# A change to a kernel

A Trainium2 kernel in raw Bass. Each change is traced through the code before it is run; then its result is given, and at the end why.

## The inputs

From the reference program:

~~~python
D_MODEL = 1024
BATCH = 1
SEQ = 2048
DEPTH = 2
BLOCK = 128
MLA_HEADS = 6
MLA_Q_RANK = 192
MLA_KV_RANK = 128
MLA_NOPE = 64
MLA_ROPE = 32
MLA_V = 64
DIFF_HEADS = 4
DIFF_QK = 32
DIFF_V = 64
SWA_HEADS = 6
SWA_KV_HEADS = 2
SWA_DIM = 64
WINDOW = 128
W_MLA = MLA_HEADS * MLA_V
W_DIFF = DIFF_HEADS * DIFF_V
W_SWA = SWA_HEADS * SWA_DIM
D_MIX = W_MLA + W_DIFF + W_SWA
IN_SIZES = (MLA_Q_RANK, MLA_KV_RANK, MLA_ROPE,
            DIFF_HEADS * 2 * DIFF_QK, DIFF_HEADS * 2 * DIFF_QK, W_DIFF,
            W_SWA, SWA_KV_HEADS * SWA_DIM, SWA_KV_HEADS * SWA_DIM,
            D_MIX)
D_IN = sum(IN_SIZES)
REL_BUCKETS = 32
REL_MAX_DIST = 128
BIAS_HEADS = DIFF_HEADS + SWA_HEADS
ROPE_THETA = 10000.0
DEEPNORM_ALPHA = (2 * DEPTH) ** 0.25
DEEPNORM_BETA = (8 * DEPTH) ** -0.25
kernel_name = "hymba_style_mla_diff_swa_encoder"
_drawn_inputs = setup_inputs
def setup_inputs(seed: int = 0) -> dict:
    key = jax.random.key(seed)
    ks = jax.random.split(key, 14)
    f32 = jnp.float32
    nrm = lambda k, shape, sc: jax.random.normal(k, shape, f32) * sc
    return {
        "x": nrm(ks[0], (BATCH, SEQ, D_MODEL), 1.0),
        "w_in": nrm(ks[1], (DEPTH, D_MODEL, D_IN), D_MODEL ** -0.5),
        "mla_q_norm": 1.0 + nrm(ks[2], (DEPTH, MLA_Q_RANK), 0.02),
        "mla_kv_norm": 1.0 + nrm(ks[3], (DEPTH, MLA_KV_RANK), 0.02),
        "mla_w_uq": nrm(ks[4], (DEPTH, MLA_Q_RANK, MLA_HEADS * (MLA_NOPE + MLA_ROPE)), MLA_Q_RANK ** -0.5),
        "mla_w_ukv": nrm(ks[5], (DEPTH, MLA_KV_RANK, MLA_HEADS * (MLA_NOPE + MLA_V)), MLA_KV_RANK ** -0.5),
        "diff_lambda": nrm(ks[6], (DEPTH, 4, DIFF_QK), 0.1),
        "diff_subln": 1.0 + nrm(ks[7], (DEPTH, DIFF_V), 0.02),
        "swa_sink": nrm(ks[8], (DEPTH, SWA_HEADS), 0.5),
        "rel_bias": nrm(ks[9], (REL_BUCKETS, BIAS_HEADS), 0.3),
        "w_out": nrm(ks[10], (DEPTH, D_MIX, D_MODEL), DEEPNORM_BETA * D_MIX ** -0.5),
        "ln_g": 1.0 + nrm(ks[11], (DEPTH, D_MODEL), 0.02),
        "ln_b": nrm(ks[12], (DEPTH, D_MODEL), 0.02),
    }
def setup_inputs(seed=0):
    import zlib
    import numpy as np
    out = dict(_drawn_inputs(seed))
    spreads = {}
    factors = {'mla_q_norm': 8.0,
     'mla_kv_norm': 8.0,
     'mla_w_uq': 3.834,
     'mla_w_ukv': 3.647,
     'diff_lambda': 8.0,
     'diff_subln': 8.0,
     'swa_sink': 64.0,
     'rel_bias': 4.791}
    for name, (base, spread) in spreads.items():
        noise = np.random.default_rng([zlib.crc32(name.encode()), seed]).standard_normal(out[name].shape)
        drawn = base * np.exp(spread * noise) if base else spread * noise
        out[name] = __import__('jax').numpy.asarray(drawn.astype(out[name].dtype))
    for name, factor in factors.items():
        out[name] = (out[name] * factor).astype(out[name].dtype)
    return out
~~~

## The kernel

This version passes the check below. Parts that the changes do not touch are left out, as marked.

~~~python
import math
from contextlib import ExitStack
import numpy as np
import concourse.bass as bass
from concourse import mybir
ALU = mybir.AluOpType
ACT = mybir.ActivationFunctionType
F32 = mybir.dt.float32
F32R = mybir.dt.float32r
AX = mybir.AxisListType
ds = bass.ds
DEPTH = 2
SEQ = 2048
D = 1024
P = 128
KD = D // P
NB = SEQ // P
CH = 512
NCH = SEQ // CH
MLA_HEADS, Q_RANK, KV_RANK, NOPE, ROPE, DV = 6, 192, 128, 64, 32, 64
DIFF_HEADS, DIFF_QK = 4, 32
SWA_HEADS, SWA_KV, SWA_DIM, WINDOW = 6, 2, 64, 128
GRP = SWA_HEADS // SWA_KV
D_MIX = (MLA_HEADS + DIFF_HEADS + SWA_HEADS) * DV
# ... lines 25 to 31 left out
T_GATE, T_DQ, T_DK, T_SQ, T_SK = 0, 8, 10, 12, 15
N_RAW, N_SPLIT = 8, 8
N_TILES = N_RAW + N_SPLIT
V_HEADS = MLA_HEADS + DIFF_HEADS + SWA_KV
# ... lines 36 to 42 left out
def build(nc, x, w_in, w_lat, w_val, q_norm, kv_norm, w_uq, w_uk, w_uv, lam_vecs, subln, sink, rel_bias,
          w_out, ln_g, ln_b, c_ident, c_rope, c_rope_tok, c_onehot, c_window, c_sides, c_blocks, c_rows,
          c_scales, c_pairs, out):
    dram = lambda name, shape: nc.dram_tensor(name, shape, F32).ap()
# ... lines 47 to 49 left out
    band_f_d = dram("band_f_d", (SWA_HEADS, P, 3 * P))
    side_d = dram("side_d", (DIFF_HEADS, 32, SEQ))
    block_d = dram("block_d", (32, SEQ))
    raw_d = dram("raw_d", (N_RAW, P, SEQ))
    split_d = dram("split_d", (2, N_SPLIT * P, SEQ))
# ... lines 55 to 57 left out
    v_d = dram("v_d", (V_HEADS, P, NB, DV))
    o_d = dram("o_d", (D_MIX, SEQ))
    x1_d = dram("x1_d", (SEQ, D))
    with ExitStack() as top:
        ident = top.enter_context(nc.sbuf_tensor("ident", [P, P], F32))
        ident_r = top.enter_context(nc.sbuf_tensor("ident_r", [P, P], F32R))
        ones = top.enter_context(nc.sbuf_tensor("ones", [P, P], F32))
        psum = top.enter_context(nc.psum_tensor("psum", [P, 8, 512], F32))
        totals = top.enter_context(nc.sbuf_tensor("totals", [P, 2, NB, DIFF_HEADS], F32))
        shared = (nc, top, ident, ident_r, ones, psum)
        for layer in range(DEPTH):
            src = x if layer == 0 else x1_d
            dst = out if layer == DEPTH - 1 else x1_d
            tables = (rel_bias, c_onehot, c_window, c_sides, c_blocks, c_rows, c_scales,
                      rel_d, skew_d, band_f_d) if layer == 0 else None
            with ExitStack() as ahead:
                carry = carried(shared, layer, ahead)
                input_projection(shared, layer, carry, c_ident, src, w_in, w_lat, w_val, q_norm, kv_norm, w_uq, w_uk,
                                 w_uv, c_rope, c_rope_tok, raw_d, split_d, mq_d, mk_d, kr_d, v_d)
# ... lines 77 to 86 stand in the diff
    used = []
    def sem(n):
        used.append(nc.alloc_semaphore(f"{name}_{n}"))
        return used[-1]
# ... lines 91 to 94 left out
    sb = lambda n, shape, dt=F32: ctx.enter_context(nc.sbuf_tensor(f"{name}_{n}", shape, dt))
    two = lambda n: [sem(f"{n}{b}") for b in range(2)]
    return ctx, sb, sem, two
def carried(shared, layer, ahead):
    nc = shared[0]
    sb = lambda n, shape, dt=F32: ahead.enter_context(nc.sbuf_tensor(f"carry{layer}_{n}", shape, dt))
# ... lines 101 to 108 stand in the diff
    latent = [part(weights, n, SEQ) for n in range(6)]
    maps = lambda t, n: part(t, n, 2 * SEQ).rearrange("p (m n) -> p m n", n=SEQ)
    carry = {
        "wl_hi": tokens[0], "wl_lo": tokens[1], "wv_hi": tokens[2], "wv_lo": tokens[3],
        "q_a": latent[0], "k_a": latent[1], "q_b": latent[2], "k_b": latent[3],
        "q_rest": latent[4].rearrange("p (b c n) -> p b c n", b=2, n=CH), "k_rest": latent[5],
        "q_odd": maps(weights, 0), "k_odd": maps(weights, 1),
# ... lines 116 to 123 stand in the diff
        "vecs": sb("vecs", [P, 4, DIFF_QK]),
        "row_max": sb("row_max", [P, 2, SEQ // 2 // P, NCH]),
# ... lines 126 to 132 stand in the diff
        nc.all_engine_barrier()
    ahead.callback(clear)
    return carry, sems
def load_latent_leads(sp, h, q_a, k_a, loaded, mq_d, mk_d, kr_d):
    inc = lambda dst, src: sp.dma_start(dst.bitcast(F32), src).then_inc(loaded, 16)
# ... lines 138 to 140 left out
def load_latent_stack(sp, h, q_a, k_a, q_b, k_b, q_rest, loaded, mq_d, mk_d, kr_d):
    K = NOPE + ROPE
    inc = lambda dst, src: sp.dma_start(dst.bitcast(F32), src).then_inc(loaded, 16)
# ... lines 144 to 153 left out
def input_projection(shared, layer, carry, c_ident, x, w_in, w_lat, w_val, q_norm, kv_norm, w_uq, w_uk, w_uv, c_rope, c_rope_tok,
                     raw_d, split_d, mq_d, mk_d, kr_d, v_d):
    nc, top, ident, ident_r, ones, psum = shared
    ctx, sb, sem, two = stage(shared, f"in{layer}")
    GROUP = 3 * P
    HALF, HB = SEQ // 2, NB // 2
# ... lines 160 to 163 left out
    WSLOTS, SLOTS = 2, 3
# ... lines 165 to 179 left out
    order = []
# ... lines 181 to 205 left out
    carry, carry_sems = carry
    x_lo, x_rows, wl_hi, wl_lo, wv_hi, wv_lo, rot_a, rot_b, uq_hi = (
        carry[n] for n in ("x_lo", "x_rows", "wl_hi", "wl_lo", "wv_hi", "wv_lo", "rot_a", "rot_b", "uq_hi"))
    q_a, k_a, q_b, k_b, q_rest, k_rest, row_max, neg_max, m_rows = (
        carry[n] for n in ("q_a", "k_a", "q_b", "k_b", "q_rest", "k_rest", "row_max", "neg_max", "m_rows"))
    a_loaded, s_loaded, m_loaded, rest_loaded, ones_in_place, swept, maxed, negated, m_turned, m_copied = (
        carry_sems[n] for n in ("a_loaded", "s_loaded", "m_loaded", "rest_loaded", "ones_set", "swept", "maxed",
                                "negated", "m_turned", "m_copied"))
    with ctx:
        x_hi = sb("x_hi", [P, KD, HALF], F32R)
        w_raw = sb("w_raw", [P, WSLOTS, KD, P])
        w_hi = sb("w_hi", [P, WSLOTS, KD, P], F32R)
        w_lo = sb("w_lo", [P, WSLOTS, KD, P], F32R)
# ... lines 219 to 237 left out
        GROUPS = [(wl_hi, wl_lo, w_lat, 0, 0), (wl_hi, wl_lo, w_lat, 1, 1), (wv_hi, wv_lo, w_val, 0, 2),
# ... lines 239 to 260 left out
        ident_loaded, ident_ready, ones_set = sem("ident_loaded"), sem("ident_ready"), sem("ones_set")
# ... lines 262 to 267 left out
        def use_bank(u, rows=slice(0, P)):
# ... lines 269 to 285 left out
        with nc.Block() as block:
            @block.sync
            def _(sp):
# ... lines 289 to 304 left out
                def load_group(n):
                    hi, lo, src, part, piece = GROUPS[n]
                    sp.dma_start(pieces[piece], src[layer, :, PIECE * part:PIECE * (part + 1)]
                                 ).then_inc(piece_loaded[piece], 16)
                def store_latent(c, part):
# ... lines 310 to 314 left out
                    for kind, t in JOB_PARTS[part]:
# ... lines 316 to 322 left out
                        if kind == "turn":
                            sp.wait_ge(rot_lo, 2 * c + t + 1)
                            heads, width, dst = range(4 * t, 4 + 2 * t), ROPE, lambda h: mq_d[h, :, NOPE:, at]
                        else:
                            sp.wait_ge(lat_lo, len(LOWS) * c + low_at[kind, t] + 1)
                            heads, width = range(2 * t, 2 * t + 2), NOPE
                            dst = (lambda h: mq_d[h, :, 0:NOPE, at]) if kind == "query" else (lambda h: mk_d[h, :, :, at])
# ... lines 330 to 337 left out
                def store_tile(g):
# ... lines 339 to 345 left out
                    rows = slice((t - N_RAW) * P, (t - N_RAW + 1) * P)
# ... lines 347 to 414 left out
            def _(pool):
# ... lines 416 to 423 left out
                def turn(c, n):
                    rows = slice(0, P) if n == 0 else slice(0, 2 * ROPE)
# ... lines 426 to 591 left out
            def _(act):
# ... lines 593 to 598 left out
                def latent(c, part):
                    def high(kind, n):
                        s = slot_of["lat", c, kind, n]
                        act.wait_ge(out_stored[s], stored_before["lat", c, kind, n])
                        rows = slice(0, P)
                        if kind == "turn":
                            act.wait_ge(rot_sum, 2 * c + n + 1)
                            if n == 1:
                                rows = slice(0, 2 * ROPE)
                            src = rot_a[rows, :]
                        else:
                            u = c * NU + use_at[kind, n]
                            act.wait_ge(use_psum, u + 1)
                            src = use_bank(u)
# ... lines 613 to 634 left out
                def group(n):
                    hi, lo, src, part, piece = GROUPS[n]
# ... lines 637 to 702 left out
            def _(dve):
# ... lines 704 to 733 left out
                def group(n):
                    hi, lo, src, part, piece = GROUPS[n]
# ... lines 736 to 828 left out
def latent_attention(shared, layer, tables, carry, lam_vecs, split_d, band_d, side_d, block_d,
                     mq_d, mk_d, kr_d, v_d, o_d):
    nc, top, ident, ident_r, ones, psum = shared
    ctx, sb, sem, two = stage(shared, f"mla{layer}")
    K, H = NOPE + ROPE, MLA_HEADS
    HALF = SEQ // 2
    UNITS, STEPS = 2 * H, 2 * H * NB
# ... lines 836 to 841 left out
    carry, carry_sems = carry
    o_out, q_rest, k_rest, row_max, neg_max, m_rows = (
        carry[n] for n in ("o_out", "q_rest", "k_rest", "row_max", "neg_max", "m_rows"))
    o_stored = [carry_sems[f"o_stored{b}"] for b in range(2)]
    swept, maxed, negated, m_turned, m_copied = (
        carry_sems[n] for n in ("swept", "maxed", "negated", "m_turned", "m_copied"))
    with ctx:
        q_a, k_a, q_b, k_b = ([carry[n], sb(n, [P, SEQ], F32R)] for n in ("q_a", "k_a", "q_b", "k_b"))
        v_op = sb("v_op", [P, 2, NB, DV])
# ... lines 851 to 853 left out
        v_loaded = two("v_loaded")
        a_loaded, s_loaded, m_loaded = ([carry_sems[n], sem(f"{n}1")] for n in ("a_loaded", "s_loaded", "m_loaded"))
        scored, exped, pool_added, pv_done, pv_copied, z_psum, o_ready = (
            sem(n) for n in ("scored", "exped", "pool_added", "pv_done", "pv_copied", "z_psum", "o_ready"))
        inverted, dve_added = sem("inverted"), sem("dve_added")
        if tables:
# ... lines 860 to 870 left out
            rows = sb("rows", [32, 2])
# ... lines 872 to 887 left out
        with nc.Block() as block:
            @block.sync
            def _(sp):
# ... lines 891 to 898 left out
                def store(u):
                    h, c = u // 2, u % 2
                    sp.wait_ge(o_ready, u + 1)
                    dst = o_d[h * DV:(h + 1) * DV, c * HALF:(c + 1) * HALF].rearrange("d (a n) -> a d n", n=CH)
# ... lines 903 to 943 left out
                                       carry_sems["loaded"], carry_sems["v_loaded"], split_d, v_d, band_d, side_d, block_d)
# ... lines 945 to 950 left out
            def _(pe):
# ... lines 952 to 966 left out
                def scores(s):
# ... lines 968 to 974 left out
                    keys = slice(kb * P, (kb + 1) * P)
# ... lines 976 to 982 left out
                def rest(s):
# ... lines 984 to 988 left out
                            pe.wait_ge(carry_sems["ones_set"], 2)
                            pe.wait_ge(carry_sems["rest_loaded"], 32)
                    for a in range(2):
                        rows = slice(a * NOPE, a * NOPE + ROPE + 1)
# ... lines 993 to 1043 left out
            def _(act):
# ... lines 1045 to 1059 left out
                for s in range(STEPS + LAG + 1):
# ... lines 1061 to 1080 left out
                    if tables and NB <= s < NB + 4 * DIFF_HEADS + 4 and s % 2 == 0:
                        n = (s - NB) // 2
                        h, at = n // 2, n % 2 * HALF
                        src, dst = (side_b[:, h, :], side_d[h]) if h < DIFF_HEADS else (blocks[:, :], block_d)
# ... lines 1085 to 1181 left out
def diff_attention(shared, layer, carry, split_d, v_d, band_d, side_d, block_d, o_d, totals):
    nc, top, ident, ident_r, ones, psum = shared
    ctx, sb, sem, two = stage(shared, f"diff{layer}")
    H = DIFF_HEADS
    UNITS, GROUPS = H * NB, H * NB // 2
    HALF = SEQ // 2
# ... lines 1188 to 1191 left out
    LOADS = 16 * 14
    carry, carry_sems = carry
    vecs, lam_loaded = carry["vecs"], carry_sems["lam_loaded"]
    with ctx:
        q_op = [carry["q_op"], carry["q_odd"]]
        k_op = [carry["k_op"], carry["k_odd"]]
        v_op = [carry["v_op"], sb("v_op", [P, NB, DV])]
# ... lines 1199 to 1203 left out
        band = [carry["band"], carry["band_odd"]]
# ... lines 1205 to 1211 left out
        loaded, v_loaded = [carry_sems["loaded"], sem("loaded1")], [carry_sems["v_loaded"], sem("v_loaded1")]
        o_stored = two("o_stored")
        lam_chain, dots_ready, dots_exp = (sem(n) for n in ("lam_chain", "dots_ready", "dots_exp"))
        scored, maxed, shifted, exped, summed, inverted, ratio_ready = (
            sem(n) for n in ("scored", "maxed", "shifted", "exped", "summed", "inverted", "ratio_ready"))
        act_scaled, times_ratio, mixed, turn_done, copied, pv_done, odd_out, o_ready = (
            sem(n) for n in ("act_scaled", "times_ratio", "mixed", "turn_done", "copied", "pv_done", "odd_out", "o_ready"))
# ... lines 1219 to 1221 left out
        with nc.Block() as block:
            @block.sync
            def _(sp):
                def load(h):
                    b = h % 2
                    load_diff_head(sp, h, q_op[b], k_op[b], v_op[b], band[b], loaded[b], v_loaded[b], split_d, v_d,
                                   band_d, side_d, block_d)
                def store(h):
                    b, row = h % 2, (MLA_HEADS + h) * DV
                    sp.wait_ge(o_ready, (h + 1) * (NB // 2))
                    sp.dma_start(o_d[row:row + DV, :], o_head[:, b, :]).then_inc(o_stored[b], 16)
                load(1)
                for h in range(H):
# ... lines 1235 to 1240 stand in the diff
            def band_pieces(qb):
                lo_, hi_ = max(qb - 1, 0) * P, min(qb + 2, NB) * P
                cuts = [lo_] + [c for c in range(CH, SEQ, CH) if lo_ < c < hi_] + [hi_]
                return [(a, z, a - (qb - 1) * P) for a, z in zip(cuts, cuts[1:])]
            @block.tensor
            def _(pe):
                def scores(n, m, half):
                    h, qb = n // NB, n % NB
                    b, at = h % 2, slice(qb * P, (qb + 1) * P)
                    if qb == 0 and m == 0 and half == 0:
                        pe.wait_ge(loaded[b], LOADS * (h // 2 + 1))
                        pe.wait_ge(v_loaded[b], 32 * (h // 2 + 1))
                    i = 4 * n + 2 * m + half
                    if i >= SLOTS:
                        pe.wait_ge(exped, i - SLOTS + 1)
                    dst = banks(n, m, half)
                    pieces = [p for p in band_pieces(qb) if p[0] // CH // 2 == half]
                    for c in range(2):
                        mine = [p for p in pieces if p[0] // CH == 2 * half + c]
                        last = nc.tensor.matmul(dst[:, c, :], q_op[b][:, m, at],
# ... lines 1261 to 1267 left out
                    last.then_inc(scored, 1)
# ... lines 1269 to 1309 left out
            def copy_args(n, c):
                dst = turned[:, n // 2 % 2, 4 * c:4 * c + 4, n % 2 * P:(n % 2 + 1) * P]
                return dst, psum[:, TURN, :].rearrange("p (k n) -> p k n", n=P)
            @block.scalar
            def _(act):
                def exp(n, m):
# ... lines 1316 to 1320 left out
                    dst = probs[:, n % DEEP, :] if m == 0 else probs1[:, n % DEEP1, :]
# ... lines 1322 to 1331 left out
                def copy(n, c):
# ... lines 1333 to 1337 left out
                    dst, src = copy_args(n, c)
                    nc.scalar.activation(dst, src, ACT.Copy).then_inc(copied, 1)
                def odd_half(g):
# ... lines 1341 to 1343 left out
                    if g >= 2:
                        act.wait_ge(o_ready, g - 1)
                    nc.scalar.activation(odd[:, g % 2, :], psum[DV:P, PV, 0:2 * P], ACT.Copy).then_inc(odd_out, 1)
                act.wait_ge(dots_ready, 1)
                nc.scalar.activation(dots[:, 2:4], dots[:, 0:2], ACT.Exp).then_inc(dots_exp, 1)
                for n in range(UNITS + DRAIN + 2):
# ... lines 1350 to 1354 left out
                    if 1 <= n <= UNITS:
# ... lines 1356 to 1361 left out
            def _(pool):
                for n in range(UNITS):
# ... lines 1364 to 1369 left out
                    nc.gpsimd.tensor_tensor(probs[:, n % DEEP, 0:HALF], probs[:, n % DEEP, 0:HALF],
                                            probs1[:, n % DEEP1, 0:HALF], ALU.add).then_inc(mixed, 1)
                    nc.gpsimd.tensor_tensor(third, third, ratio[:, n % 2:n % 2 + 1].broadcast_to([P, HALF]), ALU.mult
                                            ).then_inc(times_ratio, 1)
# ... lines 1374 to 1379 stand in the diff
                    dve.wait_ge(scored, 4 * n + 2 * m + half + 1)
                    nc.vector.tensor_reduce(row_max[:, n % 2, m, half:half + 1], banks(n, m, half), AX.XY, ALU.max
                                            ).then_inc(maxed, 1)
                def to_shift(n, m):
                    dve.wait_ge(maxed, 4 * n + 2 * m + 2)
                    if n >= 2:
                        dve.wait_ge(exped, 4 * (n - 2) + 2 * m + 2)
# ... lines 1387 to 1389 left out
                def ratios(n):
                    if not 0 <= n < UNITS:
                        return
                    h, qb = n // NB, n % NB
                    dve.wait_ge(exped, 4 * (n + 1))
                    nc.vector.tensor_reduce(totals[:, :, qb, h], row_sum[:, n % 2, :, :], AX.X, ALU.add
                                            ).then_inc(summed, 1)
                    dve.wait_ge(summed, n + 1)
                    nc.vector.reciprocal(inv1[:, n % 2:n % 2 + 1], totals[:, 1, qb, h:h + 1]).then_inc(inverted, 1)
# ... lines 1399 to 1404 left out
                def copy(n, c):
# ... lines 1406 to 1410 left out
                    dst, src = copy_args(n, c)
                    nc.vector.tensor_copy(dst, src).then_inc(copied, 1)
                def output(g):
# ... lines 1414 to 1419 left out
                    nc.vector.tensor_tensor(o_head[:, h % 2, at:at + 2 * P], psum[0:DV, PV, 0:2 * P],
                                            odd[:, g % 2, :], ALU.add).then_inc(o_ready, 1)
# ... lines 1422 to 1433 left out
                for n in range(UNITS + DRAIN + 2):
                    on = n < UNITS
# ... lines 1436 to 1442 left out
                    if on:
                        maximum(n, 1, 0)
                        maximum(n, 1, 1)
# ... lines 1446 to 1468 stand in the diff
        "gain": sb("gain", [P, 1]),
    }
    names = ["w_loaded", "g_loaded", "o_loaded", "consts"] + [f"o_stored{b}" for b in range(O_ROWS)]
    sems = {n: nc.alloc_semaphore(f"early{layer}_{n}") for n in names}
    def clear():
# ... lines 1474 to 1492 stand in the diff
    o_stored = [shared_sems[f"o_stored{b}"] for b in range(ROWS)]
    with ctx:
        v_op = sb("v_op", [P, SWA_KV, NB, DV])
        band = sb("band", [P, H, 3 * P])
        sinks = sb("sinks", [P, H])
        neg_sinks = sb("neg_sinks", [P, H])
        probs = sb("probs", [P, DEEP, H, 3 * P])
        turned = sb("turned", [P, 2, SWA_KV, 3, GRP * P])
        neg_top = sb("neg_top", [P, 2, H])
        row_sum = sb("row_sum", [P, 2, H])
        sink_gap = sb("sink_gap", [P, 2, H])
# ... lines 1504 to 1517 stand in the diff
        for qb in range(NB):
            first_batch.append(first_batch[-1] + SWA_KV * width(qb))
        def batches(qb):
            return [(first_batch[qb] + g * width(qb) + k, g, k) for g in range(SWA_KV) for k in range(width(qb))]
        def copy_args(qb, i):
            n, g, k = batches(qb)[i]
            return n, turned[:, qb % 2, g, k, :], psum[:, TURN0 + n % 2, 0:GRP * P]
        with nc.Block() as block:
# ... lines 1526 to 1548 stand in the diff
                             ).then_inc(g_loaded, 16)
                for d_, s_ in ((early["pairs"][:, :], c_pairs), (early["gain"][:, :], subln[layer])):
                    sp.dma_start(d_, s_).then_inc(early_consts, 16)
                for qb in range(NB):
                    sp.wait_ge(o_ready, qb + 1)
                    at = slice(qb * P, (qb + 1) * P)
                    for g in range(SWA_KV):
                        row = O0 + g * GRP * DV
                        sp.dma_start(o_d[row:row + GRP * DV, at].rearrange("(h d) n -> d h n", d=DV),
                                     o_rows[g * DV:(g + 1) * DV, qb % ROWS]).then_inc(o_stored[qb % ROWS], 16)
                    if qb == 3:
                        for b in range(2):
                            sp.wait_ge(o_stored[b], 16 * SWA_KV)
# ... lines 1562 to 1568 stand in the diff
                        w = width(qb) * P
                        row = probs[:, qb % DEEP, h, 0:w]
                        nc.gpsimd.tensor_tensor(row, row, inv[:, qb % 2, h:h + 1].broadcast_to([P, w]), ALU.mult
                                                ).then_inc(scaled, 1)
            @block.tensor
            def _(pe):
# ... lines 1575 to 1588 stand in the diff
                    if k == 0:
                        pe.wait_ge(scaled, H * qb + (g + 1) * GRP)
                    if n >= 2:
                        pe.wait_ge(copied[n % 2], n // 2)
                    for r in range(GRP):
                        last = nc.tensor.transpose(psum[:, TURN0 + n % 2, r * P:(r + 1) * P],
                                                   probs[:, qb % DEEP, g * GRP + r, k * P:(k + 1) * P], ident[:, :])
                    last.then_inc(turn_done, 1)
                def pv(qb):
# ... lines 1598 to 1603 stand in the diff
                        for g in range(SWA_KV):
                            last = nc.tensor.matmul(psum[g * DV:(g + 1) * DV, PV, 0:GRP * P], v_op[:, g, k, :],
                                                    turned[:, qb % 2, g, k - a, :], start=(k == a), stop=(k == z - 1))
                    last.then_inc(pv_done, 1)
                def squares():
                    pe.wait_ge(sq_ready, 1)
                    pe.wait_ge(early_consts, 32)
                    for tj in range(2 * (NORM1 - NORM0)):
# ... lines 1612 to 1618 stand in the diff
                            scores(n, i)
                        if 2 <= n < NB + 2 and i < len(batches(n - 2)):
                            turns(n - 2, i)
                        if i == 1 and n >= 3:
# ... lines 1623 to 1626 left out
            def _(act):
                def exp(qb, h):
                    u, w = H * qb + h, width(qb) * P
                    act.wait_ge(topped, u + 1)
                    if h == 0 and qb >= DEEP:
                        act.wait_ge(turn_done, first_batch[qb - DEEP + 1])
                    nc.scalar.activation(probs[:, qb % DEEP, h, 0:w], psum[:, u % RING, 0:w], ACT.Exp,
                                         bias=neg_top[:, qb % 2, h:h + 1], scale=-1.0,
                                         accum_out=row_sum[:, qb % 2, h:h + 1]).then_inc(exped, 1)
                def sink_term(qb):
                    act.wait_ge(gapped, qb + 1)
                    nc.scalar.activation(sink_exp[:, qb % 2, :], sink_gap[:, qb % 2, :], ACT.Exp).then_inc(sink_exped, 1)
                def copy(qb, i):
                    n, dst, src = copy_args(qb, i)
# ... lines 1641 to 1643 left out
                    nc.scalar.activation(dst, src, ACT.Copy).then_inc(copied[0], 1)
                def cast(n):
                    if n == 0:
                        act.wait_ge(scored, H * NB)
                        act.wait_ge(w_loaded, 16 * KD)
# ... lines 1649 to 1673 left out
            def _(dve):
                def tops(qb, h):
                    u, (a, z) = H * qb + h, window(qb)
                    w, off, e = (z - a) * P, (a - qb + 1) * P, qb % 2
                    dve.wait_ge(scored, u + 1)
                    nc.vector.tensor_tensor_reduce(psum[:, u % RING, 0:w], psum[:, u % RING, 0:w],
                                                   band[:, h, off:off + w], -SWA_SCALE, neg_sinks[:, h:h + 1],
                                                   ALU.add, ALU.min, neg_top[:, e, h:h + 1]).then_inc(topped, 1)
                def gaps(qb):
                    dve.wait_ge(topped, H * (qb + 1))
                    nc.vector.tensor_tensor(sink_gap[:, qb % 2, :], sinks[:, :], neg_top[:, qb % 2, :], ALU.add
                                            ).then_inc(gapped, 1)
                def inverses(qb):
                    e = qb % 2
                    dve.wait_ge(exped, H * (qb + 1))
                    dve.wait_ge(sink_exped, qb + 1)
# ... lines 1690 to 1694 left out
                def copy(qb, i):
                    n, dst, src = copy_args(qb, i)
# ... lines 1697 to 1699 left out
                    nc.vector.tensor_copy(dst, src).then_inc(copied[1], 1)
                def output(qb):
                    dve.wait_ge(pv_done, qb + 1)
                    if qb >= ROWS:
# ... lines 1704 to 1710 stand in the diff
                    dve.wait_ge(w_cast, n + 1)
                    k = ORDER[n]
                    nc.vector.tensor_tensor(w_lo[:, k, :], w_raw[:, k, :], w_hi[:, k, :], ALU.subtract).then_inc(w_cut, 1)
                def gate_part(n):
# ... lines 1715 to 1718 left out
                    nc.vector.tensor_tensor(o_in[:, a:z], o_in[:, a:z], gate[:, a:z], ALU.mult).then_inc(part_gated, 1)
                for n in range(NB + 3):
                    if n == NB + 2:
                        for k in range(3, KD):
                            cut(k)
                    for i in range(H):
# ... lines 1725 to 1740 left out
def output_projection(shared, layer, early, x, raw_d, o_d, totals, ln_g, ln_b, dst):
    nc, top, ident, ident_r, ones, psum = shared
    ctx, sb, sem, two = stage(shared, f"out{layer}")
    CO = 2 * P
    NCO, TB = SEQ // CO, CO // P
# ... lines 1746 to 1749 left out
    early, shared_sems = early
    w_hi, w_lo, z_hi, pairs, gain = (early[n] for n in ("w_hi", "w_lo", "z_hi", "pairs", "gain"))
    o_stored = [shared_sems[f"o_stored{b}"] for b in range(O_ROWS)]
    with ctx:
        o_in = [early["o_in"], sb("o_in", [P, KD, CO])]
        gate = [early["gate"], sb("gate", [P, KD, CO])]
        sq = [early["sq"], sb("sq", [P, NT, CO])]
        z_lo = sb("z_lo", [P, 2, KD, CO], F32R)
        eps_sq = sb("eps_sq", [P, NB, DIFF_HEADS])
        mean_sq = sb("mean_sq", [P, 2, NR])
        rms_inv = sb("rms_inv", [P, 2, NR])
        spread = sb("spread", [P, 2, NR, DV])
# ... lines 1762 to 1769 stand in the diff
        rstd = sb("rstd", [P, 2])
        rows_loaded = sem("rows_loaded")
        o_loaded, g_loaded, x_loaded, y_stored = two("o_loaded"), two("g_loaded"), two("x_loaded"), two("y_stored")
        const_ready, gain_ready, part_gated, part_hi, part_lo = (
            sem(n) for n in ("const_ready", "gain_ready", "part_gated", "part_hi", "part_lo"))
        sq_ready, sq_psum, mean_ready, rms_ready, spread_ready, turned, normed = (
            sem(n) for n in ("sq_ready", "sq_psum", "mean_ready", "rms_ready", "spread_ready", "turned", "normed"))
        gated, z_hi_ready, z_lo_ready, y_psum = (sem(n) for n in ("gated", "z_hi_ready", "z_lo_ready", "y_psum"))
        summed, stats_ready, moments_ready, rstd_ready, centred, scaled, shifted = (
            sem(n) for n in ("summed", "stats_ready", "moments_ready", "rstd_ready", "centred", "scaled", "shifted"))
        with nc.Block() as block:
            @block.sync
            def _(sp):
                def load_chunk(c):
                    at = slice(c * CO, (c + 1) * CO)
                    sp.dma_start(o_in[c % 2][:, :, :], o_d[:, at].rearrange("(k p) n -> p k n", p=P)
                                 ).then_inc(o_loaded[c % 2], 16)
                    sp.dma_start(gate[c % 2][:, :, :], raw_d[T_GATE:N_RAW, :, at].rearrange("k p n -> p k n")
                                 ).then_inc(g_loaded[c % 2], 16)
                def load_x(n):
                    sp.dma_start(x_in[:, n % 2, :], x[n * P:(n + 1) * P, :]).then_inc(x_loaded[n % 2], 16)
                def store(n):
                    sp.wait_ge(shifted, n + 1)
                    sp.dma_start(dst[n * P:(n + 1) * P, :], res[:, n % 2, :]).then_inc(y_stored[n % 2], 16)
                load_x(0)
                for b in range(O_ROWS):
                    sp.wait_ge(o_stored[b], 16 * SWA_KV * NB // O_ROWS)
# ... lines 1797 to 2016 left out
    kb, qb = np.arange(NB)[:, None], np.arange(NB)[None, :]
# ... lines 2018 to 2080 left out
~~~

## The check

Each version is built for the chip and then run in the instruction-level simulator with its race detector on. The run must end, and the outputs must be finite and agree with the reference within bounds. A version can fail by a data race, a semaphore race, a deadlock, NaN or inf, wrong values, a read of memory that it has not written, or a refusal by the build. The simulator fills memory that was never written with NaN and refuses most reads of bytes that still belong to an earlier tile.

## Change 1, to the kernel above

~~~diff
--- before.py
+++ after.py
@@ -77,10 +77,10 @@
                 latent_attention(shared, layer, tables, carry, lam_vecs, split_d, band_d, side_d, block_d,
                                  mq_d, mk_d, kr_d, v_d, o_d)
                 diff_attention(shared, layer, carry, split_d, v_d, band_d, side_d, block_d, o_d, totals)
-            with ExitStack() as ahead:
-                early = early_output(shared, layer, ahead)
-                window_attention(shared, layer, early, sink, split_d, v_d, band_f_d, raw_d, w_out, subln, c_pairs, o_d)
-                output_projection(shared, layer, early, src, raw_d, o_d, totals, ln_g, ln_b, dst)
+                with ExitStack() as late:
+                    early = early_output(shared, layer, carry, late)
+                    window_attention(shared, layer, early, sink, split_d, v_d, band_f_d, raw_d, w_out, subln, c_pairs, o_d)
+                    output_projection(shared, layer, early, src, raw_d, o_d, totals, ln_g, ln_b, dst)
 def stage(shared, name):
     nc = shared[0]
     ctx = ExitStack()
@@ -101,8 +101,8 @@
     GROUP = 3 * P
     weights = sb("weights", [P, 4 * KD * GROUP], F32R)
     firsts = sb("firsts", [P, 4 * SEQ], F32R)
-    rows = sb("rows", [P, NB * DV])
-    pair = sb("pair", [P, 2, CH])
+    rows = sb("rows", [P, NB * DV + 2 * CH])
+    pair = rows[:, NB * DV:NB * DV + 2 * CH].rearrange("p (a n) -> p a n", a=2)
     ups = sb("ups", [P, 2 * MLA_HEADS * (NOPE + 2 * ROPE)], F32R)
     part = lambda t, n, size: t[:, n * size:(n + 1) * size]
     tokens = [part(weights, n, KD * GROUP).rearrange("p (k n) -> p k n", n=GROUP) for n in range(4)]
@@ -116,8 +116,15 @@
         "band_odd": weights[:, 4 * SEQ:4 * SEQ + 6 * P].rearrange("p (a n) -> p a n", a=2),
         "x_lo": firsts[:, :].rearrange("p (k n) -> p k n", n=SEQ // 2),
         "q_op": maps(firsts, 0), "k_op": maps(firsts, 1),
-        "x_rows": rows[:, :], "v_op": rows[:, :].rearrange("p (b d) -> p b d", d=DV),
-        "rot_a": pair[:, 0, :], "rot_b": pair[:, 1, :], "o_out": pair[:, :, :],
+        "x_rows": rows[:, 0:NB * DV], "v_op": rows[:, 0:NB * DV].rearrange("p (b d) -> p b d", d=DV),
+        "o_in": rows[:, :].rearrange("p (k n) -> p k n", n=2 * P),
+        "rot_a": pair[:, 0, :], "rot_b": pair[:, 1, :], "o_out": pair,
+        "queries": weights[:, :].rearrange("p (c h n) -> p c h n", c=NCH, n=CH),
+        "keys": part(firsts, 0, 2 * SEQ).rearrange("p (h n) -> p h n", n=SEQ),
+        "keys_lo": part(firsts, 1, 2 * SEQ).rearrange("p (h n) -> p h n", n=SEQ),
+        "w_hi": weights[:, 0:KD * D].rearrange("p (k n) -> p k n", n=D),
+        "z_hi": weights[:, KD * D:KD * D + 4 * KD * P].rearrange("p (b k n) -> p b k n", b=2, n=2 * P),
+        "w_lo": firsts[:, :].rearrange("p (k n) -> p k n", n=D),
         "uq_hi": ups[:, :].rearrange("p (b n) -> p b n", b=2),
         "band": ups[:, 0:6 * P].rearrange("p (a n) -> p a n", a=2),
         "m_rows": ups[0:SEQ // 2 // P, 6 * P:8 * P].rearrange("p (b n) -> p b n", b=2),
@@ -126,7 +133,7 @@
         "neg_max": sb("neg_max", [P, 2, SEQ // 2 // P]),
     }
     names = ["loaded", "v_loaded", "lam_loaded", "o_stored0", "o_stored1", "a_loaded", "s_loaded", "m_loaded",
-             "rest_loaded", "ones_set", "swept", "maxed", "negated", "m_turned", "m_copied"]
+             "rest_loaded", "ones_set", "swept", "maxed", "negated", "m_turned", "m_copied", "keys_loaded", "q_loaded", "zeroed"]
     sems = {n: nc.alloc_semaphore(f"carry{layer}_{n}") for n in names}
     def clear():
         nc.clear_and_free_semaphores(list(sems.values()))
@@ -1235,6 +1242,21 @@
                     store(h)
                     if h + 2 < H:
                         load(h + 2)
+                    if h == H - 2:
+                        for part in range(2):
+                            rows = slice((T_SK - T_DQ) * P, (T_SK - T_DQ) * P + SWA_KV * SWA_DIM)
+                            src = split_d[part, rows, :].rearrange("(g d) n -> d g n", d=SWA_DIM)
+                            if part == 0:
+                                for r in range(2):
+                                    sp.dma_start(carry["keys"][r * SWA_DIM:(r + 1) * SWA_DIM].bitcast(F32), src
+                                                 ).then_inc(carry_sems["keys_loaded"], 16)
+                            else:
+                                sp.dma_start(carry["keys_lo"][0:SWA_DIM].bitcast(F32), src
+                                             ).then_inc(carry_sems["keys_loaded"], 16)
+                            rows = slice((T_SQ - T_DQ) * P, (T_SQ - T_DQ) * P + SWA_HEADS * SWA_DIM)
+                            sp.dma_start(carry["queries"][part * SWA_DIM:(part + 1) * SWA_DIM, NCH - 1].bitcast(F32),
+                                         split_d[part, rows, 0:CH].rearrange("(h d) n -> d h n", d=SWA_DIM)
+                                         ).then_inc(carry_sems["q_loaded"], 16)
                 for b in range(2):
                     sp.wait_ge(carry_sems[f"o_stored{b}"], 16 * 2 * MLA_HEADS)
                     sp.wait_ge(o_stored[b], 16 * H // 2)
@@ -1374,6 +1396,9 @@
                     pool.wait_ge(times_ratio, 2 * n + 2)
                     nc.gpsimd.tensor_tensor(probs[:, n % DEEP, HALF:SEQ], probs[:, n % DEEP, HALF:SEQ], third, ALU.add
                                             ).then_inc(mixed, 1)
+                pool.wait_ge(o_ready, (H - 1) * (NB // 2))
+                pool.wait_ge(mixed, 2 * UNITS)
+                nc.gpsimd.memset(carry["keys_lo"][SWA_DIM:P].bitcast(F32), 0.0).then_inc(carry_sems["zeroed"], 1)
             @block.vector
             def _(dve):
                 def maximum(n, m, half):
@@ -1446,23 +1471,15 @@
                         to_shift(n, 1)
                     if n % 2:
                         output((n - 5) // 2)
-def early_output(shared, layer, ahead):
+def early_output(shared, layer, carry, ahead):
     nc = shared[0]
     CO = 2 * P
     NT = DIFF_HEADS * DV // P
     sb = lambda n, shape, dt=F32: ahead.enter_context(nc.sbuf_tensor(f"early{layer}_{n}", shape, dt))
-    queries = sb("queries", [P, SWA_HEADS * SEQ], F32R)
-    keys = sb("keys", [P, 2 * SWA_KV * SEQ], F32R)
-    early = {
-        "q_op": queries[:, :].rearrange("p (h n) -> p h n", n=SEQ),
-        "k_op": keys[:, 0:SWA_KV * SEQ].rearrange("p (h n) -> p h n", n=SEQ),
-        "k_lo": keys[:, SWA_KV * SEQ:2 * SWA_KV * SEQ].rearrange("p (h n) -> p h n", n=SEQ),
-        "w_hi": queries[:, 0:KD * D].rearrange("p (k n) -> p k n", n=D),
-        "z_hi": queries[:, KD * D:KD * D + 2 * KD * CO].rearrange("p (b k n) -> p b k n", b=2, n=CO),
-        "w_lo": keys[:, 0:KD * D].rearrange("p (k n) -> p k n", n=D),
+    early = {n: carry[0][n] for n in ("queries", "keys", "keys_lo", "w_hi", "w_lo", "z_hi", "o_in")}
+    early |= {
         "w_raw": sb("w_raw", [P, KD, D]),
         "gate": sb("gate", [P, KD, CO]),
-        "o_in": sb("o_in", [P, KD, CO]),
         "sq": sb("sq", [P, NT, CO]),
         "o_rows": sb("o_rows", [P, O_ROWS, GRP, P]),
         "pairs": sb("pairs", [P, P]),
@@ -1474,19 +1491,18 @@
         nc.clear_and_free_semaphores(list(sems.values()))
         nc.all_engine_barrier()
     ahead.callback(clear)
-    return early, sems
+    return early, sems | carry[1]
 def window_attention(shared, layer, early, sink, split_d, v_d, band_f_d, raw_d, w_out, subln, c_pairs, o_d):
     nc, top, ident, ident_r, ones, psum = shared
     ctx, sb, sem, two = stage(shared, f"win{layer}")
-    SQ0, SK0 = (T_SQ - T_DQ) * P, (T_SK - T_DQ) * P
+    SQ0 = (T_SQ - T_DQ) * P
     O0 = (MLA_HEADS + DIFF_HEADS) * DV
     RING, TURN0, PV = 5, 5, 7
-    LOADS = 16 * 6
     H = SWA_HEADS
     DEEP, ROWS = 3, O_ROWS
     CO = 2 * P
     early, shared_sems = early
-    q_op, k_op, k_lo, o_rows = (early[n] for n in ("q_op", "k_op", "k_lo", "o_rows"))
+    queries, k_op, k_lo, o_rows = (early[n] for n in ("queries", "keys", "keys_lo", "o_rows"))
     w_raw, w_hi, w_lo, gate, o_in, z_hi = (early[n] for n in ("w_raw", "w_hi", "w_lo", "gate", "o_in", "z_hi"))
     w_loaded, g_loaded, o_loaded, early_consts = (
         shared_sems[n] for n in ("w_loaded", "g_loaded", "o_loaded", "consts"))
@@ -1504,14 +1520,18 @@
         sink_exp = sb("sink_exp", [P, 2, H])
         denom = sb("denom", [P, 2, H])
         inv = sb("inv", [P, 2, H])
-        loaded = [sem(f"loaded{c}") for c in range(NCH)]
-        consts, zeroed, negated, scored, topped, exped, gapped, sink_exped = (
-            sem(n) for n in ("consts", "zeroed", "negated", "scored", "topped", "exped", "gapped", "sink_exped"))
+        q_loaded = [shared_sems["q_loaded"]] + [sem(f"q_loaded{c}") for c in range(1, NCH)]
+        v_loaded = [sem(f"v_loaded{c}") for c in range(NCH)]
+        consts, negated, scored, topped, exped, gapped, sink_exped = (
+            sem(n) for n in ("consts", "negated", "scored", "topped", "exped", "gapped", "sink_exped"))
         denoms, inverted, scaled, turn_done, pv_done, o_ready = (
             sem(n) for n in ("denoms", "inverted", "scaled", "turn_done", "pv_done", "o_ready"))
         copied = [sem(f"{n}_copied") for n in ("act", "dve")]
         w_cast, w_cut, part_gated, part_hi, sq_ready = (
             sem(n) for n in ("w_cast", "w_cut", "part_gated", "part_hi", "sq_ready"))
+        def q_op(h, qb):
+            at = qb * P % CH
+            return queries[:, (qb * P // CH - 1) % NCH, h, at:at + P]
         window = lambda qb: (max(qb - 1, 0), min(qb + 2, NB))
         width = lambda qb: window(qb)[1] - window(qb)[0]
         first_batch = [0]
@@ -1526,23 +1546,19 @@
             @block.sync
             def _(sp):
                 sp.dma_start(sinks[:, :], sink[layer:layer + 1, :].partition_broadcast(P)).then_inc(consts, 16)
-                sp.dma_start(band[:, :, :], band_f_d.rearrange("h p n -> p h n")).then_inc(consts, 16)
+                for a in range(0, H, GRP):
+                    sp.dma_start(band[:, a:a + GRP, :], band_f_d[a:a + GRP].rearrange("h p n -> p h n")).then_inc(consts, 16)
                 for c in range(NCH):
                     at = slice(c * CH, (c + 1) * CH)
-                    for part in range(2):
-                        src = split_d[part, SQ0:SQ0 + H * SWA_DIM, at].rearrange("(h d) n -> d h n", d=SWA_DIM)
-                        sp.dma_start(q_op[part * SWA_DIM:(part + 1) * SWA_DIM, :, at].bitcast(F32), src
-                                     ).then_inc(loaded[c], 16)
-                    keys = [split_d[part, SK0:SK0 + SWA_KV * SWA_DIM, at].rearrange("(g d) n -> d g n", d=SWA_DIM)
-                            for part in range(2)]
-                    for r in range(2):
-                        sp.dma_start(k_op[r * SWA_DIM:(r + 1) * SWA_DIM, :, at].bitcast(F32), keys[0]
-                                     ).then_inc(loaded[c], 16)
-                    sp.dma_start(k_lo[0:SWA_DIM, :, at].bitcast(F32), keys[1]).then_inc(loaded[c], 16)
                     blocks = slice(c * CH // P, (c + 1) * CH // P)
                     sp.dma_start(v_op[:, :, blocks, :],
                                  v_d[MLA_HEADS + DIFF_HEADS:V_HEADS, :, blocks, :].rearrange("g p b d -> p g b d")
-                                 ).then_inc(loaded[c], 16)
+                                 ).then_inc(v_loaded[c], 16)
+                    if c:
+                        for part in range(2):
+                            src = split_d[part, SQ0:SQ0 + H * SWA_DIM, at].rearrange("(h d) n -> d h n", d=SWA_DIM)
+                            sp.dma_start(queries[part * SWA_DIM:(part + 1) * SWA_DIM, c - 1].bitcast(F32), src
+                                         ).then_inc(q_loaded[c], 16)
                 for k in range(KD):
                     sp.dma_start(w_raw[:, k, :], w_out[layer, k * P:(k + 1) * P, :]).then_inc(w_loaded, 16)
                 sp.dma_start(gate[:, :, :], raw_d[T_GATE:N_RAW, :, 0:CO].rearrange("k p n -> p k n")
@@ -1562,7 +1578,6 @@
                         sp.dma_start(o_in[:, :, :], o_d[:, 0:CO].rearrange("(k p) n -> p k n", p=P)).then_inc(o_loaded, 16)
             @block.gpsimd
             def _(pool):
-                nc.gpsimd.memset(k_lo[SWA_DIM:P, :, :].bitcast(F32), 0.0).then_inc(zeroed, 1)
                 for qb in range(NB):
                     pool.wait_ge(inverted, qb + 1)
                     for h in range(H):
@@ -1575,14 +1590,14 @@
                 def scores(qb, h):
                     u, (a, z) = H * qb + h, window(qb)
                     w = (z - a) * P
-                    keys, at = slice(a * P, z * P), slice(qb * P, (qb + 1) * P)
-                    if h == 0 and (qb == 0 or (z - 1) * P % CH == 0):
-                        pe.wait_ge(loaded[(z - 1) * P // CH], LOADS)
+                    keys = slice(a * P, z * P)
+                    if h == 0 and qb * P % CH == 0:
+                        pe.wait_ge(q_loaded[qb * P // CH], 32)
                     if u >= RING:
                         pe.wait_ge(exped, u - RING + 1)
                     dst = psum[:, u % RING, 0:w]
-                    nc.tensor.matmul(dst, q_op[:, h, at], k_op[:, h // GRP, keys], start=True, stop=False)
-                    nc.tensor.matmul(dst, q_op[:, h, at], k_lo[:, h // GRP, keys], start=False, stop=True
+                    nc.tensor.matmul(dst, q_op(h, qb), k_op[:, h // GRP, keys], start=True, stop=False)
+                    nc.tensor.matmul(dst, q_op(h, qb), k_lo[:, h // GRP, keys], start=False, stop=True
                                      ).then_inc(scored, 1)
                 def turns(qb, i):
                     n, g, k = batches(qb)[i]
@@ -1598,6 +1613,8 @@
                     a, z = window(qb)
                     if qb >= 1:
                         pe.wait_ge(o_ready, qb)
+                    if qb == 0 or (z - 1) * P % CH == 0:
+                        pe.wait_ge(v_loaded[(z - 1) * P // CH], 16)
                     for b in range(2):
                         pe.wait_ge(copied[b], first_batch[qb + 1] // 2)
                     for k in range(a, z):
@@ -1612,7 +1629,8 @@
                         t, j = divmod(tj, NORM1 - NORM0)
                         nc.tensor.matmul(psum[:, SUMS, 2 * tj:2 * tj + 2], early["sq"][:, j, t * P:(t + 1) * P],
                                          early["pairs"][:, DV - 1:DV + 1], start=True, stop=True)
-                pe.wait_ge(zeroed, 1)
+                pe.wait_ge(shared_sems["zeroed"], 1)
+                pe.wait_ge(shared_sems["keys_loaded"], 16 * 3)
                 for n in range(NB + 3):
                     for i in range(H):
                         if n < NB:
@@ -1704,7 +1722,7 @@
                         dve.wait_ge(o_stored[qb % ROWS], 16 * SWA_KV * (qb // ROWS))
                     nc.vector.tensor_copy(o_rows[:, qb % ROWS], psum[:, PV, 0:GRP * P].rearrange(
                         "p (h n) -> p h n", n=P)).then_inc(o_ready, 1)
-                dve.wait_ge(consts, 32)
+                dve.wait_ge(consts, 48)
                 nc.vector.tensor_scalar(neg_sinks[:, :], sinks[:, :], -1.0, None, ALU.mult).then_inc(negated, 1)
                 dve.wait_ge(negated, 1)
                 def cut(n):
@@ -1762,8 +1780,7 @@
         gain_s = sb("gain_s", [P, 1])
         g_row = sb("g_row", [P, D])
         b_row = sb("b_row", [P, D])
-        x_in = sb("x_in", [P, 2, D])
-        res = sb("res", [P, 2, D])
+        x_in, res = early["w_raw"][:, 0:2, :], early["w_raw"][:, 2:4, :]
         stats = sb("stats", [P, 2, 2, 6])
         moments = sb("moments", [P, 2, 2])
         half_neg = sb("half_neg", [P, NR])
~~~

### Trace

1. The diff, hunk by hunk.
   - Top level: the window and output stages now run inside `ahead`, with a nested `late` stack.
   - `carried`: `rows` grows to 2048 words and `pair` becomes a view of it. The new views are `o_in`, `queries`, `keys`, `keys_lo`, `w_hi`, `z_hi` and `w_lo`. The new semaphores are `keys_loaded`, `q_loaded` and `zeroed`.
   - Diff stage, sync: after `store(2)`, key and first query loads go into `firsts` and `weights`.
   - Diff stage, pool: a closing memset of `keys_lo[64:128]`.
   - `early_output`: buffers come from `carry[0]`, and it returns `sems | carry[1]`.
   - Window: per-chunk `q_loaded` and `v_loaded`, chunked `q_op(h, qb)`, band loaded in two DMAs, `consts` wait 48, new PE waits, and the memset removed.
   - Output: `x_in` and `res` become views of `w_raw`.

2. View sizes. `weights` holds 4*8*384 = 12288 words, and `queries` as (c=4, h=6, n=512) fills it exactly. `w_hi` is words 0..8191 and `z_hi` 8192..12287 (4*8*128 = 4096). `firsts` holds 8192 words: `keys` 0..4095, `keys_lo` 4096..8191, `w_lo` all of it. `o_in` is 8*256 = 2048, equal to `rows`. Every view stays in bounds.

3. Does the early load in the diff stage overwrite something live? `keys` lies on `q_op` and `keys_lo` on `k_op`, the even-head buffers. At h = 2, `store(2)` waits `o_ready` >= 3*8 = 24. Output group 23 comes after units 0..47 through score, exp, transpose and PV, so head 2's reads are over, and no load for h = 4 follows. Query chunk 0 goes to slot 3, words 9216..12287. The odd head 3 uses `q_odd` 0..4095, `k_odd` 4096..8191 and `band_odd` 8192..8959. There is no overlap, so the load is safe.

4. Source shapes: the key rows are (15-8)*128 = 896..1023, seen as [64, 2, 2048]; the query rows are 512..895, seen as [64, 6, 512]. Both match their destinations. `keys_loaded` gets 3*16 = 48, as `pe.wait_ge(shared_sems["keys_loaded"], 16 * 3)` asks. `q_loaded` gets 32, also as asked.

5. The pool memset writes partitions 64..127 of the even `k_op` after `pool.wait_ge(o_ready, (H - 1) * (NB // 2))`, again 24. The DMA writes partitions 0..63 only. The instruction is an SBUF fp32 memset, legal on GpSimd, and PE waits `zeroed` >= 1.

6. Window loads. `q_op(h, qb)` takes slot (qb//4 - 1) mod 4: qb = 0 gives 3, qb = 4 gives 0, qb = 15 gives 2. The DMA for c writes slot c - 1, which agrees. PE waits `q_loaded[qb//4]` >= 32 at qb = 0, 4, 8, 12. The old combined load wait also covered V; now `pv` waits `v_loaded` for chunk (z-1)//4 at qb = 0 (z = 2, chunk 0), qb = 3 (z = 5, chunk 1), 7 and 11, each before that block is first read. `consts` is 16 + 2*16 = 48. These counts hold.

7. Is space still enough in the window stage? In bytes per partition: top tensors 2048. Carry is 49152 + 32768 + 8192 + 6144 + 512 + 256 + 64 = 97088. Early without `o_rows` is 32768 + 8192 + 2048 + 512 + 32 = 43552. Window is 8192 + 9216 + 27648 + 18432 + 336 = 63824. The sum is 206512 plus 1536 per `O_ROWS`. The Trainium skill's SBUF page gives about 208 KiB usable, 212992. With 4 rows the sum is 212656, which fits narrowly; with 2 it fits easily. `O_ROWS` is defined in a left-out line, so a refusal is not shown.

8. The semaphore dictionary. `early_output` builds `names = ["w_loaded", "g_loaded", "o_loaded", "consts"] + [f"o_stored{b}" for b in range(O_ROWS)]`. `carried` also lists `"o_stored0", "o_stored1"`. Which wins in `sems | carry[1]`? In Python's dict union the right operand wins, so `shared_sems["o_stored0"]` and `["o_stored1"]` are now the carry's semaphores, not the early ones. No other name collides: `loaded` and `v_loaded` of the carry are absent from the early list, and `consts` is absent from the carry.

9. What do those two hold at window start? The diff stage ends with `sp.wait_ge(carry_sems[f"o_stored{b}"], 16 * 2 * MLA_HEADS)`, so each is at 192. The carry semaphores are cleared only by `clear`, a callback of `ahead`, which now exits after the output stage. Could the stage context clear them? `used` collects only what that stage's `sem` allocates, and these were allocated in `carried`. So both begin at 192 in the window.

10. Follow the waits. DVE `output(qb)` for qb >= ROWS waits `o_stored[qb % ROWS]` >= 32*(qb//ROWS). With 4 rows, at qb = 4 it needs 32 while 192 is already there; at qb = 12 it needs 96, also passed. With 2 rows, qb = 2 needs 32 and also passes. So `nc.vector.tensor_copy(o_rows[:, qb % ROWS], ...)` may overwrite slot 0 while the two stores of an earlier qb still read it. Does anything else order them? `o_ready` runs from DVE to sync only, and the Trainium skill's DMA page names the full completion increment as the ordering an author has. Nothing closes this.

11. A second place: at qb == 3 sync does `sp.wait_ge(o_stored[b], 16 * SWA_KV)` for b = 0, 1 and then loads `o_in` from `o_d[:, 0:CO]`. The wait for 32 passes at once on 192, yet the stores of qb 0 and 1 wrote those very DRAM columns on the same queue. The same page says two DMAs on one engine or queue are not ordered. The load therefore reads DRAM that nothing orders after the writes. The output stage's `16 * SWA_KV * NB // O_ROWS` (128 with 4 rows) is passed early in the same way.

12. Could this count as a semaphore race instead? The 192 is settled by a wait before the window begins, so waits for 32 are met by old, ordered increments with no ambiguity. What is left unordered is the memory access itself.

13. Remaining places. `x_in` and `res` over `w_raw`: the casts and cuts that read it end with the window block. `o_in` over `rows`: head 2's `v_op` and the latent output stores finish before the diff stage ends. `w_lo` over `keys`: the cast waits `scored` >= 96, after all score matmuls, and the cut waits `w_cast`. These hold.

14. Weighing. The name collision is certain at build time of the dictionary and strips the ordering from the `o_rows` reuse and from the `o_in` load of layer 0. The detector should report unordered accesses there before any output is compared. The tight SBUF sum is the lesser risk. The forecast is a data race.

Verdict before the run: it fails with a data race (chance of passing: 4 in 100).

### Result

The version failed with a data race.

~~~text
RaceCondition: Single-core race (core 0)
READ(o_d) without proper synchronization with prior op WRITE(o_d) that updates carry0_o_stored0 to 208, but this READ only waited on carry0_o_stored0 >= 192. Both are SDMA packets (numbered per (queue, engine) ring, over the whole run, in the order their producers registered them): prior is packets on HWDGE queue of SP (qSPDynamicHW) engines 0,1,2,3,4,5,6,7,8,9,10,11,12,13,14,15 (#441 on engine 0); current is packets on HWDGE queue of SP (qSPDynamicHW) engines 0,1,2,3,4,5,6,7,8,9,10,11,12,13,14,15 (#449 on engine 0): the two DMAs spray these bytes over their engines differently (or the simulat [cut]
Prior Instruction I-16912 :  SP DMACopy wait:S[win0_o_ready]>=1 out=[dt.float32@o_d_set+1310720:[[2048, 64], [131072, 3], [1, 128]]] in=[dt.float32@early0_o_rows_set:[[1536, 64], [128, 3], [1, 128]]] queue=qSPDynamicHW mode=Copy oob_is_err=True cce_op=AluOpType.bypass single_packet=False ant_dge_precooked=False  update:S[carry0_o_stored0]+=16
Current Instruction I-16925 :  SP DMACopy wait:S[carry0_o_stored1]>=32 out=[dt.float32@carry0_rows_set:[[2048, 128], [256, 8], [1, 256]]] in=[dt.float32@o_d_set:[[2048, 128], [262144, 8], [1, 256]]] queue=qSPDynamicHW mode=Copy oob_is_err=True cce_op=AluOpType.bypass single_packet=False ant_dge_precooked=True  update:S[early0_o_loaded]+=16
~~~

## Trying a fix

Steps 8, 9 and 11 found it: `sems | carry[1]` hands the window `carry0_o_stored0`, already at 192. The qb 0 store raises it to 208, while the read of `o_d` needs only 32. The early semaphores must win the two shared names.

~~~diff
--- before.py
+++ after.py
@@ -1492,5 +1492,5 @@
         nc.all_engine_barrier()
     ahead.callback(clear)
-    return early, sems | carry[1]
+    return early, carry[1] | sems
 def window_attention(shared, layer, early, sink, split_d, v_d, band_f_d, raw_d, w_out, subln, c_pairs, o_d):
     nc, top, ident, ident_r, ones, psum = shared
~~~

The early `o_stored` semaphores start at zero, so the waits for 32 cover both stores of a block before `o_in` is loaded or `o_rows` is reused; the output stage's totals count again too. Both sets were allocated already, so space and semaphore totals stay. `keys_loaded`, `q_loaded` and `zeroed` still come from the carry. The remaining risk is a fault in the new overlays that this race hid; the trace found none. Chance of passing: 88 in 100.

The patched version passed the check.

The pass confirms that the early semaphores restore the order of the `o_in` load. It tested no run of the reversed union on a chip. The patch cures the fault and gives up no part of the change. The first try's "must win the two shared names" is too strong: renaming the early `f"o_stored{b}"` in `names`, and where it is looked up, would also keep the pairs apart.

## Why change 1 failed

A wait for a count orders only the increments that it needs, and here the earlier stage had already supplied them. Before the change `early_output` returned `sems` alone, so 32 meant two landed stores. By the Trainium skill's DMA page, two DMAs on one queue are not ordered without the full completion increment. A chip would be exposed too: the load may read stale `o_d`.

The trace in hindsight. Step 8 decided it, and step 9 supplied the count. Step 11 named the reported pair. Step 10's `o_rows` overwrite is a second victim of the same line; the message does not name it, and the repair restores its wait as well. One sentence of step 10 is false: it says that `o_ready` runs from DVE to sync only, yet `pv` on PE also runs `pe.wait_ge(o_ready, qb)`. That wait does not hold for a store to end, so the step's conclusion stands. Step 11's remark on the output stage is too wide: with 4 rows only the waits on `o_stored[0]` and `o_stored[1]` were met by the carry's 192, while `o_stored[2]` and `o_stored[3]` have no namesake in `carried` and still counted from zero. Steps 7 and 10 left open whether there are 2 or 4 rows. The message settles it: the partition step of `early0_o_rows` is 1536 elements, which is 4 * 3 * 128, so `O_ROWS` is 4 and step 7's sum is 212656 bytes. The build accepted the kernel, and the patched version ran to its end, so the space suffices.

To carry over. When a change merges two dictionaries of semaphores or lengthens a semaphore's life, list the keys on both sides and ask what value the winner already holds at the first wait.
